# A change to a kernel

A Trainium2 kernel in raw Bass. Each change is traced through the code before it is run; then its result is given, and at the end why.

## The inputs

From the reference program:

~~~python
D_MODEL = 1024
BATCH = 1
SEQ = 2048
DEPTH = 1
DEC_BATCH = 8
DEC_SEQ = 4
PAST_LEN = 8192
PAGE_SIZE = 128
HEAD_DIM = 64
MIX_WIDTH = D_MODEL
N_HEADS_SB = (MIX_WIDTH // HEAD_DIM) // 2
N_HEADS_DIL = MIX_WIDTH // HEAD_DIM - N_HEADS_SB
W_SB = N_HEADS_SB * HEAD_DIM
W_DIL = N_HEADS_DIL * HEAD_DIM
DILATIONS = ((128, 1), (512, 4), (2048, 16))
W_MAX = max(w for w, _ in DILATIONS)
ROT_DIM = HEAD_DIM // 4
ROPE_THETA = 500000.0
Q_BLOCK = 128
PLE_DIM = 256
SB_BIAS_INIT = -8.0
EPS = 1e-6
kernel_name = "hymba_stickbreak_dilated_decoder_step"
_drawn_inputs = setup_inputs
def setup_inputs(seed: int = 0) -> dict:
    key = jax.random.key(seed)
    ks = jax.random.split(key, 24)
    f32 = jnp.float32
    n_pages = PAST_LEN // PAGE_SIZE
    n_used = DEC_BATCH * n_pages
    n_phys = n_used + max(1, n_used // 4)
    n_buf = min(W_MAX, PAST_LEN)
    nrm = lambda k, shp, sc=1.0: jax.random.normal(k, shp, f32) * sc
    page_table = jax.random.permutation(ks[0], n_phys)[:n_used].reshape(DEC_BATCH, n_pages).astype(jnp.int32)
    return {
        "x_prompt": nrm(ks[1], (BATCH, SEQ, D_MODEL)),
        "x_sample": nrm(ks[2], (DEC_BATCH, DEC_SEQ, D_MODEL)),
        "cache_k_sb": nrm(ks[3], (DEPTH, n_phys, PAGE_SIZE, N_HEADS_SB, HEAD_DIM)),
        "cache_v_sb": nrm(ks[4], (DEPTH, n_phys, PAGE_SIZE, N_HEADS_SB, HEAD_DIM)),
        "cache_k_win": nrm(ks[5], (DEPTH, DEC_BATCH, n_buf, N_HEADS_DIL, HEAD_DIM)),
        "cache_v_win": nrm(ks[6], (DEPTH, DEC_BATCH, n_buf, N_HEADS_DIL, HEAD_DIM)),
        "page_table": page_table,
        "p_prompt": nrm(ks[7], (DEPTH, BATCH, SEQ, PLE_DIM)),
        "p_sample": nrm(ks[8], (DEPTH, DEC_BATCH, DEC_SEQ, PLE_DIM)),
        "attn_norm": 1.0 + nrm(ks[9], (DEPTH, D_MODEL), 0.02),
        "w_in": nrm(ks[10], (DEPTH, D_MODEL, 4 * MIX_WIDTH), D_MODEL ** -0.5),
        "sb_bias": SB_BIAS_INIT + nrm(ks[18], (DEPTH, N_HEADS_SB), 0.1),
        "q_norm_dil": 1.0 + nrm(ks[11], (DEPTH, HEAD_DIM), 0.02),
        "k_norm_dil": 1.0 + nrm(ks[12], (DEPTH, HEAD_DIM), 0.02),
        "out_norm_sb": 1.0 + nrm(ks[13], (DEPTH, W_SB), 0.02),
        "out_norm_dil": 1.0 + nrm(ks[14], (DEPTH, W_DIL), 0.02),
        "w_out": nrm(ks[15], (DEPTH, MIX_WIDTH, D_MODEL), MIX_WIDTH ** -0.5),
        "w_ple": nrm(ks[16], (DEPTH, PLE_DIM, D_MODEL), PLE_DIM ** -0.5),
        "w_ple_gate": nrm(ks[17], (DEPTH, D_MODEL, D_MODEL), D_MODEL ** -0.5),
    }
def setup_inputs(seed=0):
    import zlib
    import numpy as np
    out = dict(_drawn_inputs(seed))
    spreads = {}
    factors = {'attn_norm': 2.82,
     'q_norm_dil': 8.0,
     'k_norm_dil': 3.121,
     'out_norm_sb': 8.0,
     'out_norm_dil': 8.0}
    for name, (base, spread) in spreads.items():
        noise = np.random.default_rng([zlib.crc32(name.encode()), seed]).standard_normal(out[name].shape)
        drawn = base * np.exp(spread * noise) if base else spread * noise
        out[name] = __import__('jax').numpy.asarray(drawn.astype(out[name].dtype))
    for name, factor in factors.items():
        out[name] = (out[name] * factor).astype(out[name].dtype)
    return out
~~~

## The kernel

This version passes the check below. Parts that the changes do not touch are left out, as marked.

~~~python
import math
import concourse.bass as bass
from concourse import mybir
from contextlib import ExitStack
F32 = mybir.dt.float32
F32R = mybir.dt.float32r
I32 = mybir.dt.int32
ALU = mybir.AluOpType
ACT = mybir.ActivationFunctionType
AX = mybir.AxisListType
P = 128
D = 1024
# ... lines 13 to 23 left out
KC = D // P
# ... lines 25 to 40 left out
    def sem(self, name):
        self.used.append(self.nc.alloc_semaphore(name=f"{self.tag}_{name}"))
        return self.used[-1]
# ... lines 44 to 54 left out
def hold(eng, sem, value):
    eng.wait_ge(sem, value)
    if not isinstance(value, int):
        eng.sem_inc(TICK[0], 1)
TICK = [None]
def steps(eng, body):
    for item in (0, 1, 2):
        body(item, item % 2, item // 2)
    with eng.Fori(1, TILES // 2 - 1) as o:
# ... lines 64 to 73 left out
def load_prompt_quarter(sp, t, held, p, Q, loaded):
    qk_in = held[:, :].rearrange("p (a n d) -> p a n d", a=2, d=P)
    tiles = slice(Q * TILES // 4, (Q + 1) * TILES // 4)
    for i, src in enumerate((t["q_sb"], flat(t["k_sb_p"]))):
        rows = src.rearrange("(n p) c -> p n c", p=P)
        sp.dma_start(qk_in[:, i, tiles, :], rows[:, tiles, p * P:(p + 1) * P]).then_inc(loaded[Q], 16)
def project(nc, t, half, held, ahead_loaded, pair_loaded):
# ... lines 81 to 86 left out
    with ctx:
        m = Mem(nc, ctx, f"proj{half}")
        w_hi = m.sb("w_hi", [P, KC, GROUPS * W], F32R)
        w_lo = m.sb("w_lo", [P, KC, GROUPS * W], F32R)
        xT_hi = m.sb("xT_hi", [P, 2, KC, P], F32R)
        xT_lo = m.sb("xT_lo", [P, 2, KC, P], F32R)
        out = m.sb("out", [P, 2, GROUPS * W])
        g_attn = m.sb("g_attn", [P, KC])
# ... lines 95 to 109 left out
        w_hi_done = m.sem("w_hi_done")
        w_split = m.sem("w_split")
# ... lines 112 to 134 left out
        stage = out[:, :, :].rearrange("p a (b d) -> p (a b) d", d=D)
# ... lines 136 to 153 left out
        def room(c):
            return next_rows[:, c, :] if c < AHEAD else stage[:, c % 4, :]
        def loaded(eng, c):
            if c < AHEAD:
                eng.wait_ge(ahead_loaded[c], 16)
            else:
                eng.wait_ge(w_loaded[c % 4], 16 * ((c - AHEAD) // 4 + 1))
        def kept(item, slot):
            n = rows_of(item)
            by_chunk = "p (c r) -> p c r"
            hi, lo, scale = t["xT_hi"][bass.ts(item, P), :], t["xT_lo"][bass.ts(item, P), :], t["x_scale"][bass.ts(item, P), :]
            return ((xT_hi[:, slot, :, 0:n].bitcast(F32), hi.rearrange(by_chunk, r=P)[:, :, 0:n]),
                    (xT_lo[:, slot, :, 0:n].bitcast(F32), lo.rearrange(by_chunk, r=P)[:, :, 0:n]),
# ... lines 167 to 169 left out
        def _(sp):
# ... lines 171 to 181 left out
            for c in range(AHEAD, 2 * KC):
                if c >= AHEAD + 4:
                    hold(sp, w_split, c - 3)
# ... lines 185 to 271 left out
        def _(dve):
            dve.wait_ge(norm_loaded, 16)
            def split(c):
                k, cols = c // 2, slice((c % 2) * D, (c % 2 + 1) * D)
                dve.wait_ge(w_hi_done, c + 1)
                nc.vector.scalar_tensor_tensor(out=w_lo[:, k, cols], in0=room(c), scalar=g_attn[:, k:k + 1],
                                               in1=w_hi[:, k, cols].bitcast(F32), op0=ALU.mult,
                                               op1=ALU.subtract).then_inc(w_split, 1)
            def low_parts(item, slot, use):
# ... lines 281 to 283 left out
                for b in range(2):
                    dve.wait_ge(hi_done, 2 * item + b + 1)
                    src = ps_T[:, b, :].rearrange("p (c r) -> p c r", r=P)[:, :, 0:n]
                    nc.vector.tensor_tensor(xT_lo[:, slot, 4 * b:4 * b + 4, 0:n], src,
                                            xT_hi[:, slot, 4 * b:4 * b + 4, 0:n].bitcast(F32),
                                            ALU.subtract).then_inc(lo_done, 1)
            def norm_rotate(item, slot, use):
# ... lines 291 to 312 left out
                nc.vector.tensor_tensor(x1, rt[0:n, 0], rt[0:n, 1], ALU.subtract).then_inc(qk_step, 1)
# ... lines 314 to 319 left out
            split(0)
            split(1)
            if not mixer_b:
                low_parts(0, 0, 0)
            for c in range(2, 2 * KC):
                split(c)
# ... lines 326 to 331 left out
        def _(act):
            load_exp_ln_table(nc, act)
            act.wait_ge(norm_loaded, 16)
            def high_w(c):
                k, cols = c // 2, slice((c % 2) * D, (c % 2 + 1) * D)
                loaded(act, c)
                nc.scalar.activation(w_hi[:, k, cols], room(c), ACT.Copy, scale=g_attn[:, k:k + 1]) \
                    .then_inc(w_hi_done, 1)
            def high_parts(item, slot, use):
# ... lines 341 to 346 left out
                for b in range(2):
                    act.wait_ge(x_turned, 2 * item + b + 1)
                    src = ps_T[:, b, :].rearrange("p (c r) -> p c r", r=P)[:, :, 0:n]
                    nc.scalar.activation(xT_hi[:, slot, 4 * b:4 * b + 4, 0:n], src, ACT.Copy).then_inc(hi_done, 1)
# ... lines 351 to 376 left out
            for c in range(2, 2 * KC):
# ... lines 378 to 380 left out
        def _(pe):
# ... lines 382 to 392 left out
            def body(item, slot, use):
# ... lines 394 to 398 left out
                if first(item):
                    for k in range(KC):
                        pe.wait_ge(w_split, 2 * k + 2)
                        for g in range(GROUPS):
# ... lines 403 to 407 left out
                            mm = nc.tensor.matmul(ps_G[0:n, g, :], xT_lo[:, slot, k, 0:n], w_hi[:, k, cols],
                                                  start=False, stop=(k == KC - 1))
                            if k == KC - 1:
# ... lines 411 to 414 left out
                for g in range(GROUPS):
                    if not first(item):
                        pe.wait_ge(evacuated, GROUPS * item - GROUPS + g + 1)
                    for k in range(KC):
# ... lines 419 to 423 left out
                        mm = nc.tensor.matmul(ps_G[0:n, g, :], xT_lo[:, slot, k, 0:n], w_hi[:, k, cols],
                                              start=False, stop=(k == KC - 1))
# ... lines 426 to 432 left out
def stick_breaking_prompt(nc, t, held, pair_loaded, dil_qk_loaded):
# ... lines 434 to 454 left out
    def scaled_to(g):
        return g + 1 - NQ * (g // NP) - sum(x[2] == 0 for x in STEPS[:g % NP + 1])
    def totals_to(g):
        return g + 1 - NQ * (g // NP) - sum(x[1] == 0 for x in STEPS[:g % NP + 1])
# ... lines 459 to 482 left out
    with ctx:
# ... lines 484 to 502 left out
        sp_ = m.sb("sp", [P, 3, 2, 512])
# ... lines 504 to 540 left out
        def wait_free(eng, g):
            if g < ZS:
                if g > 0:
                    eng.wait_ge(turn_lo, g)
                return
            eng.wait_ge(a_done, g - ZS + 1)
# ... lines 547 to 589 left out
        def _(dve):
# ... lines 591 to 599 left out
            nc.vector.tensor_tensor(bias_lo[:, :], bias[:, :], bias_hi[:, :].bitcast(F32), ALU.subtract).then_inc(set_up, 1)
# ... lines 601 to 608 left out
            def first_fill(n):
                dve.wait_ge(turn_hi, n + 1)
                cols = slice(n * 512, (n + 1) * 512)
                nc.vector.tensor_tensor(T_lo[:, 0, :, cols], Z[:, n + 1, :, :], T_hi[:, 0, :, cols].bitcast(F32),
                                        ALU.subtract).then_inc(turn_lo, 1)
            def fill(g):
# ... lines 615 to 617 left out
                nc.vector.tensor_tensor(T_lo[:, p % 2, :, cols], Z[:, z(g), :, fill_cols(g)],
                                        T_hi[:, p % 2, :, cols].bitcast(F32), ALU.subtract).then_inc(turn_lo, 1)
# ... lines 620 to 629 left out
            def low(g, h):
                c, b = first_col(g), g % 2
                dve.wait_ge(hi_done, 2 * g + h + 1)
                nc.vector.tensor_tensor(sp_lo[:, b, h, c:512], sp_[:, g % 3, h, c:512],
                                        sp_hi[:, b, h, c:512].bitcast(F32), ALU.subtract).then_inc(lo_done, 1)
# ... lines 635 to 832 left out
def load_dilated_qk(sp, t, buf, p, loaded):
    view = buf[:, :].rearrange("p (a n d) -> p a n d", a=2, d=P)
    for i, src in enumerate((t["q_dl"], flat(t["k_win_p"]))):
        sp.dma_start(view[:, i, :, :], src.rearrange("(n p) c -> p n c", p=P)[:, :, p * P:(p + 1) * P]).then_inc(loaded, 16)
# ... lines 837 to 846 left out
def load_paged_constants(sp, t, held, loaded):
# ... lines 848 to 851 left out
    for name, src in (("ident", "ident"), ("own", "own_head4"), ("pick", "pick4"), ("newer", "newer"), ("every", "every"),
                      ("spread", "spread"), ("fresh", "fresh")):
        sp.dma_start(v[name], t[src]).then_inc(loaded, 16)
# ... lines 855 to 858 left out
def dilated_prompt(nc, t, held, dil_qk_loaded, paged_loaded):
# ... lines 860 to 869 left out
    GROUPS = sum(CLOSES)
# ... lines 871 to 881 left out
    def group(g):
        return GROUPS * (g // NI) + sum(CLOSES[:g % NI])
    def opens(g):
        return g % NI == 0 or CLOSES[g % NI - 1]
    def fill_of(g):
        return sum(not c for c in CLOSES[:g % NI])
    def branch(g):
        return NB * (g // NI) + ITEMS[g % NI][0]
    def branch_end(b):
        return NI * (b // NB) + sum(x[0] <= b % NB for x in ITEMS)
# ... lines 892 to 895 left out
    def dmas_to(b):
        return sum(DILS[e % NB] for e in range(b % 2, b + 1, 2))
    def short(g):
        return ITEMS[g % NI][0] == 2
    def shorts(g):
        return sum(short(e) for e in range(g + 1))
    ctx = ExitStack()
    with ctx:
# ... lines 904 to 979 left out
        def _(pool):
            def finish_lse(b):
                pool.wait_ge(ln_done, b + 1)
                nc.gpsimd.tensor_tensor(lse[:, b % 2, :, :], lse[:, b % 2, :, :], keep[:, b % 2, 0, :, :],
                                        ALU.subtract).then_inc(lse_done, 1)
# ... lines 985 to 1030 left out
        def _(dve):
# ... lines 1032 to 1035 left out
            def low(p, f, src):
                dve.wait_ge(turn_hi, FILLS * p + f + 1)
                cols = slice((f % 4) * 512, (f % 4 + 1) * 512)
                nc.vector.tensor_tensor(T_lo[:, p % 2, f // 4, cols], src, T_hi[:, p % 2, f // 4, cols].bitcast(F32),
                                        ALU.subtract).then_inc(turn_lo, 1)
# ... lines 1041 to 1105 left out
        def _(act):
            load_exp_ln_table(nc, act)
            def high(p, f, src):
                act.wait_ge(turned, FILLS * p + f + 1)
                nc.scalar.activation(T_hi[:, p % 2, f // 4, (f % 4) * 512:(f % 4 + 1) * 512], src, ACT.Copy).then_inc(turn_hi, 1)
# ... lines 1111 to 1157 left out
        def _(pe):
# ... lines 1159 to 1172 left out
            def score(g):
# ... lines 1174 to 1183 left out
                hi, lo = (D_hi, D_lo) if br == 1 else (T_hi[:, u, :, :], T_lo[:, u, :, :])
# ... lines 1185 to 1189 left out
                for n, (x, pos, head) in enumerate(blocks(g)):
# ... lines 1191 to 1193 left out
                    for c, (qt, kt) in enumerate(((hi, hi), (lo, hi), (hi, lo))):
# ... lines 1195 to 1253 left out
def stick_breaking_sample(nc, t, held, paged_loaded):
# ... lines 1255 to 1266 left out
    with ctx:
# ... lines 1268 to 1288 left out
        sp_ = m.sb("sp", [P, CK])
# ... lines 1290 to 1368 left out
        def _(dve):
# ... lines 1370 to 1407 left out
            nc.vector.tensor_tensor(an[:, :, :], zn[:, :, :], Sn[:, :, ::-1], ALU.subtract).then_inc(n_step, 1)
# ... lines 1409 to 1444 left out
            def argument(n):
# ... lines 1446 to 1449 left out
                nc.vector.scalar_tensor_tensor(out=a[:, :], in0=Z[:, :], scalar=shift[:, 0:1], in1=S[:, ::-1],
                                               op0=ALU.add, op1=ALU.subtract).then_inc(arg_done, 1)
# ... lines 1452 to 1636 left out
def dilated_sample(nc, t):
# ... lines 1638 to 1644 left out
    with ctx:
# ... lines 1646 to 1700 left out
        def chunk(src, b, c):
            if c == 0:
                return src[b, WIN - 512:WIN, :].rearrange("(n p) c -> p n c", p=P)
            return src[b].rearrange("(p r) c -> p r c", r=16)[:, 0:DEC_S, :]
# ... lines 1705 to 1733 left out
        def keys_to_sbuf(eng, copy, which, st, c):
            for e in range(E):
                for n in range(NA):
                    tt = tile_of(st, c, e, n)
                    if tt % 2 == which:
                        eng.wait_ge(turned, tt + 1)
                        if st > 0:
                            eng.wait_ge(scored, 2 * (st - 1) + c + 1)
# ... lines 1742 to 1787 left out
        def _(act):
            load_exp_ln_table(nc, act)
            def plain(out, src):
                return nc.scalar.activation(out, src, ACT.Copy)
# ... lines 1792 to 1851 left out
                nc.tensor.transpose(ps_T[0:DEC_S, 2, 0:P], s[:, 1024:KEYS], ident[:, :]).then_inc(p_turned, 1)
            def weigh(st):
                for x in range(2):
                    pe.wait_ge(p_copied[x], st + 1)
                pe.wait_ge(v_new_loaded, 16 * (st + 1))
                if st > 0:
                    pe.wait_ge(o_masked, st)
                for e in range(E):
                    nc.tensor.matmul(O[e * C:(e + 1) * C, :], pT_new[:, e * C:(e + 1) * C], v_new[:, e, :], start=True,
                                     stop=False)
                for x in range(NT):
                    if x % NA == 0:
                        pe.wait_ge(v_loaded[x // NA], 16 * E * (st + 1))
                    for e in range(E):
                        mm = nc.tensor.matmul(O[e * C:(e + 1) * C, :], pT[:, x, e * C:(e + 1) * C],
                                              v_in[:, x // NA, e, x % NA, :], start=False, stop=(x == NT - 1))
                mm.then_inc(av_done, 1)
                pe.wait_ge(o_masked, st + 1)
                if st > 0:
                    pe.wait_ge(row_copied, st)
                nc.tensor.matmul(R[0:E * DEC_S, :], pick[:, :], o_own[:, :], start=True, stop=True).then_inc(picked, 1)
            for st in range(STEPS):
                for c in range(2):
                    turn_keys(st, c)
                    score(st, c)
                turn_weights(st)
                weigh(st)
def merge(nc, t):
    PC = PLE // P
    N = TILES + 1
    ctx = ExitStack()
    with ctx:
        m = Mem(nc, ctx, "merge")
        wo_hi, wo_lo = (m.sb(f"wo_{x}", [P, KC, D], F32R) for x in ("hi", "lo"))
        wg_hi, wg_lo = (m.sb(f"wg_{x}", [P, KC, D], F32R) for x in ("hi", "lo"))
        wp_hi, wp_lo = (m.sb(f"wp_{x}", [P, PC, D], F32R) for x in ("hi", "lo"))
        yT_hi, yT_lo = (m.sb(f"yT_{x}", [P, KC, P], F32R) for x in ("hi", "lo"))
        xT_hi, xT_lo = (m.sb(f"xT_{x}", [P, KC, P], F32R) for x in ("hi", "lo"))
        pT_hi, pT_lo = (m.sb(f"pT_{x}", [P, PC, P], F32R) for x in ("hi", "lo"))
        x = m.sb("x", [P, 2, D])
        y = m.sb("y", [P, D])
        out = m.sb("out", [P, D])
        z = m.sb("z", [P, 2, D])
        o = m.sb("o", [P, 2, 4, W])
        lse = m.sb("lse", [P, 2, 3, H])
        top = m.sb("top", [P, H])
        share = m.sb("share", [P, 3, H])
        total = m.sb("total", [P, H])
        p_in = m.sb("p_in", [P, 2, PLE])
        junk = m.sb("junk", [P, W])
        stat = m.sb("stat", [P, 3, 2])
        mhalf = m.sb("mhalf", [P, 2])
        g_out = m.sb("g_out", [P, KC])
        ident = m.sb("ident", [P, P])
        T = m.ps("T", [P, 2, 512])
        Out = m.ps("Out", [P, 2, 512])
        Gate = m.ps("Gate", [P, 2, 512])
        Ple = m.ps("Ple", [P, 2, 512])
        consts = m.sem("consts")
        mhalf_set = m.sem("mhalf_set")
# ... lines 1912 to 1917 stand in the diff
        share_step = m.sem("share_step")
        share_exp = m.sem("share_exp")
        z_exp = m.sem("z_exp")
        silu_step = m.sem("silu_step")
        squared = m.sem("squared")
        mean_done = m.sem("mean_done")
        rms_done = m.sem("rms_done")
        y_done = m.sem("y_done")
        y_turned, y_hi, y_split = m.sem("y_turned"), m.sem("y_hi"), m.sem("y_split")
        x1_turned, x1_hi, x1_split = m.sem("x1_turned"), m.sem("x1_hi"), m.sem("x1_split")
        p_turned, p_hi, p_split = m.sem("p_turned"), m.sem("p_hi"), m.sem("p_split")
        out_done = m.sem("out_done")
        x1_done = m.sem("x1_done")
        gate_done = m.sem("gate_done")
        gate_exp = m.sem("gate_exp")
        gate_ln = m.sem("gate_ln")
        gate_sig = m.sem("gate_sig")
        ple_done = m.sem("ple_done")
        final_step = m.sem("final_step")
        stored = m.sem("stored")
        SH, FS = 10, 4
        def rows_of(i):
            return NS if i == 0 else P
        sets = [(t["w_out"][0], wo_hi, wo_lo, k) for k in range(KC)] \
            + [(t["w_ple_gate"][0], wg_hi, wg_lo, k) for k in range(KC)] \
            + [(t["w_ple"][0], wp_hi, wp_lo, k) for k in range(PC)]
        NW = len(sets)
        def piece(s, g):
            return o[:, s, 2 * g:2 * g + 2, :].rearrange("p b c -> p (b c)")
        rooms = [z[:, 1, :], piece(1, 0), piece(1, 1), out[:, :], x[:, 1, :], piece(0, 0), piece(0, 1), z[:, 0, :]]
        room_of = [0, 1, 2] + [3, 4, 5, 6, 7] * 3
# ... lines 1949 to 1957 stand in the diff
        @block.sync
        def _(sp):
            sp.dma_start(ident[:, :], t["ident"][:, :]).then_inc(consts, 16)
            with nc.allow_non_contiguous_dma(reason="the 1024 weights of the norms, once"):
                for i, n in enumerate(("out_norm_sb", "out_norm_dil")):
                    sp.dma_start(g_out[:, 4 * i:4 * i + 4], t[n][0].rearrange("(c p) -> p c", p=P)).then_inc(consts, 16)
            def load_in(i):
                n, s = rows_of(i), i % 2
                rows = slice((i - 1) * P, i * P)
                if i == 0:
                    srcs = [t["o_sb_s"]] + [t["o_dl_s"]] * 3
                    zs, ls = [t["z_sb_s"], t["z_dl_s"]], t["lse_one"].rearrange("n (b h) -> n b h", h=H)
                else:
                    srcs = [t["o_sb"][rows, :]] + [t["o_dil"][br][rows, :] for br in range(3)]
                    zs = [t["z_sb"][rows, :], t["z_dl"][rows, :]]
                    ls = t["lse_dil"][:, rows, :].rearrange("b n h -> n b h")
                sp.dma_start(lse[0:n, s], ls).then_inc(in_loaded[s], 16)
                for g, src in enumerate(zs):
                    sp.dma_start(z[0:n, s, g * W:(g + 1) * W], src).then_inc(in_loaded[s], 16)
                for g, src in enumerate(srcs):
                    sp.dma_start(o[0:n, s, g, :], src).then_inc(in_loaded[s], 16)
            def load_x(i):
                n = rows_of(i)
                sp.dma_start(x[0:n, i % 2, :], x_s if i == 0 else t["x_prompt"][0][(i - 1) * P:i * P, :]) \
                    .then_inc(x_loaded[i % 2], 16)
            def load_p(i):
                n = rows_of(i)
                sp.dma_start(p_in[0:n, i % 2, :], p_s if i == 0 else t["p_prompt"][0, 0][(i - 1) * P:i * P, :]) \
                    .then_inc(p_loaded[i % 2], 16)
            def load_w(c):
                src, hi, lo, k = sets[c]
                sp.dma_start(stage[c], src[k * P:(k + 1) * P, :]).then_inc(w_loaded[room_of[c]], 16)
            load_in(0)
            for c in range(5):
                load_w(c)
            load_x(0)
            load_p(0)
            load_p(1)
# ... lines 1996 to 2009 stand in the diff
            for i in range(1, N + 2):
                if i >= 2:
                    sp.wait_ge(final_step, FS * (i - 2) + FS)
                    dst = y_s if i == 2 else t["y_prompt"][0][(i - 3) * P:(i - 2) * P, :]
                    sp.dma_start(dst, out[0:rows_of(i - 2), :]).then_inc(stored, 16)
                if 2 <= i < N:
                    load_x(i)
                if i + 1 < N:
                    sp.wait_ge(p_turned, i)
                    load_p(i + 1)
                if i + 3 < N:
                    sp.wait_ge(y_done, 2 * (i + 1) + 2)
                    load_in(i + 3)
            sp.wait_ge(stored, 16 * N)
        @block.gpsimd
        def _(pool):
            nc.gpsimd.memset(mhalf[:, :], -0.5).then_inc(mhalf_set, 1)
# ... lines 2027 to 2032 stand in the diff
                nc.gpsimd.tensor_scalar(stat[0:n, 1, :], stat[0:n, 0, :], 1.0 / W, EPS, ALU.mult, ALU.add) \
                    .then_inc(mean_done, 1)
                pool.wait_ge(mean_done, i + 1)
                nc.gpsimd.tensor_tensor(stat[0:n, 2, :], stat[0:n, 1, :], mhalf[0:n, :], ALU.pow).then_inc(rms_done, 1)
        @block.vector
        def _(dve):
            def split(c):
                src, hi, lo, k = sets[c]
                dve.wait_ge(w_hi_done, c + 1)
                if c < KC:
                    nc.vector.scalar_tensor_tensor(out=lo[:, k, :], in0=stage[c], scalar=g_out[:, k:k + 1],
                                                   in1=hi[:, k, :].bitcast(F32), op0=ALU.mult, op1=ALU.subtract) \
                        .then_inc(w_split, 1)
                else:
                    nc.vector.tensor_tensor(lo[:, k, :], stage[c], hi[:, k, :].bitcast(F32), ALU.subtract) \
                        .then_inc(w_split, 1)
            def prepare(i):
                n, s, sl = rows_of(i), SH * i, i % 2
                dve.wait_ge(in_loaded[sl], 16 * 7 * (i // 2 + 1))
                nc.vector.tensor_tensor(top[0:n], lse[0:n, sl, 0], lse[0:n, sl, 1], ALU.max).then_inc(share_step, 1)
                dve.wait_ge(share_step, s + 1)
                nc.vector.tensor_tensor(top[0:n], top[0:n], lse[0:n, sl, 2], ALU.max).then_inc(share_step, 1)
                dve.wait_ge(share_step, s + 2)
                nc.vector.tensor_tensor(share[0:n], lse[0:n, sl], top[0:n].unsqueeze(1).to_broadcast([n, 3, H]), ALU.subtract) \
                    .then_inc(share_step, 1)
                dve.wait_ge(z_exp, 3 * i + 1)
                nc.vector.tensor_scalar(y[0:n, :], y[0:n, :], BIG, None, ALU.min).then_inc(silu_step, 1)
                dve.wait_ge(share_exp, i + 1)
                nc.vector.tensor_tensor(total[0:n], share[0:n, 0], share[0:n, 1], ALU.add).then_inc(share_step, 1)
                dve.wait_ge(share_step, s + 4)
                nc.vector.tensor_tensor(total[0:n], total[0:n], share[0:n, 2], ALU.add).then_inc(share_step, 1)
                dve.wait_ge(share_step, s + 5)
                nc.vector.reciprocal(total[0:n], total[0:n]).then_inc(share_step, 1)
                dve.wait_ge(share_step, s + 6)
                nc.vector.tensor_tensor(share[0:n], share[0:n], total[0:n].unsqueeze(1).to_broadcast([n, 3, H]), ALU.mult) \
                    .then_inc(share_step, 1)
                dve.wait_ge(share_step, s + 7)
                branches = o[0:n, sl, 1:4, :].rearrange("p b (h d) -> p (b h) d", d=DH)
                nc.vector.tensor_tensor(branches, branches,
                                        share[0:n].rearrange("p b h -> p (b h)").unsqueeze(2).to_broadcast([n, 3 * H, DH]),
                                        ALU.mult).then_inc(share_step, 1)
                dve.wait_ge(share_step, s + 8)
                nc.vector.tensor_tensor(o[0:n, sl, 1, :], o[0:n, sl, 1, :], o[0:n, sl, 2, :], ALU.add).then_inc(share_step, 1)
                dve.wait_ge(share_step, s + 9)
                nc.vector.tensor_tensor(o[0:n, sl, 1, :], o[0:n, sl, 1, :], o[0:n, sl, 3, :], ALU.add).then_inc(share_step, 1)
                dve.wait_ge(z_exp, 3 * i + 2)
                nc.vector.scalar_tensor_tensor(out=y[0:n, :], in0=z[0:n, sl, :], scalar=-1.0, in1=y[0:n, :],
                                               op0=ALU.mult, op1=ALU.max).then_inc(silu_step, 1)
                dve.wait_ge(z_exp, 3 * i + 3)
                nc.vector.tensor_tensor(y[0:n, :], y[0:n, :], z[0:n, sl, :], ALU.mult).then_inc(silu_step, 1)
                dve.wait_ge(rms_done, i + 1)
                dve.wait_ge(silu_step, 3 * i + 3)
                for g in range(2):
                    cols = slice(g * W, (g + 1) * W)
                    nc.vector.scalar_tensor_tensor(out=y[0:n, cols], in0=o[0:n, sl, g, :], scalar=stat[0:n, 2, g:g + 1],
                                                   in1=y[0:n, cols], op0=ALU.mult, op1=ALU.mult).then_inc(y_done, 1)
            def low(i, hi, lo, hi_done, split_done):
                n = rows_of(i)
                for b in range(2):
                    dve.wait_ge(hi_done, 2 * i + b + 1)
                    src = T[:, b, :].rearrange("p (c r) -> p c r", r=P)[:, :, 0:n]
                    nc.vector.tensor_tensor(lo[:, 4 * b:4 * b + 4, 0:n], src, hi[:, 4 * b:4 * b + 4, 0:n].bitcast(F32),
                                            ALU.subtract).then_inc(split_done, 1)
            def low_p(i):
                n = rows_of(i)
                dve.wait_ge(p_hi, i + 1)
                src = T[:, 0, 0:PC * P].rearrange("p (c r) -> p c r", r=P)[:, :, 0:n]
                nc.vector.tensor_tensor(pT_lo[:, :, 0:n], src, pT_hi[:, :, 0:n].bitcast(F32), ALU.subtract).then_inc(p_split, 1)
            def residual(i):
                n = rows_of(i)
                dve.wait_ge(x_loaded[i % 2], 16 * (i // 2) + 16)
                for g in range(2):
                    dve.wait_ge(out_done, 2 * i + g + 1)
                    cols = slice(g * 512, (g + 1) * 512)
                    nc.vector.tensor_tensor(x[0:n, i % 2, cols], x[0:n, i % 2, cols], Out[0:n, g, :], ALU.add) \
                        .then_inc(x1_done, 1)
            def final_min(i):
                n = rows_of(i)
                dve.wait_ge(gate_exp, 2 * i + 2)
                nc.vector.tensor_scalar(out[0:n, :], out[0:n, :], BIG, None, ALU.min).then_inc(final_step, 1)
            def final_max(i):
                n = rows_of(i)
                dve.wait_ge(gate_ln, i + 1)
                nc.vector.scalar_tensor_tensor(out=out[0:n, :], in0=Gate[0:n, :, :].rearrange("p a c -> p (a c)"), scalar=-1.0,
                                               in1=out[0:n, :], op0=ALU.mult, op1=ALU.max).then_inc(final_step, 1)
            def final_sum(i):
                n = rows_of(i)
                dve.wait_ge(ple_done, i + 1)
                dve.wait_ge(gate_sig, i + 1)
                nc.vector.tensor_tensor(out[0:n, :], out[0:n, :], Ple[0:n, :, :].rearrange("p a c -> p (a c)"), ALU.mult) \
                    .then_inc(final_step, 1)
                dve.wait_ge(final_step, FS * i + 3)
                nc.vector.tensor_tensor(out[0:n, :], out[0:n, :], x[0:n, i % 2, :], ALU.add).then_inc(final_step, 1)
            prepare(0)
            for c in range(4):
                split(c)
            low(0, yT_hi, yT_lo, y_hi, y_split)
            for c in range(4, KC):
                split(c)
            prepare(1)
            for i in range(N + 2):
                if 0 <= i - 2:
                    final_min(i - 2)
                    final_max(i - 2)
                if 0 <= i - 1 < N:
                    low(i - 1, xT_hi, xT_lo, x1_hi, x1_split)
                if 0 <= i - 2:
                    final_sum(i - 2)
                if 0 <= i - 1 < N:
                    low_p(i - 1)
# ... lines 2143 to 2156 stand in the diff
                    prepare(i + 2)
        @block.scalar
        def _(act):
            load_exp_ln_table(nc, act)
            act.wait_ge(consts, 48)
            def high_w(c):
                src, hi, lo, k = sets[c]
                act.wait_ge(w_loaded[room_of[c]], 16 * uses_to(c))
                nc.scalar.activation(hi[:, k, :], stage[c], ACT.Copy,
                                     scale=g_out[:, k:k + 1] if c < KC else 1.0).then_inc(w_hi_done, 1)
            def prepare(i):
                n, sl = rows_of(i), i % 2
                act.wait_ge(in_loaded[sl], 16 * 7 * (i // 2 + 1))
                if i > 0:
                    act.wait_ge(y_turned, 2 * i)
                    act.wait_ge(squared, 2 * i)
                    act.wait_ge(mean_done, i)
                nc.scalar.activation(y[0:n, :], z[0:n, sl, :], ACT.Exp, scale=-1.0).then_inc(z_exp, 1)
                nc.scalar.activation(junk[0:n, :], o[0:n, sl, 0, :], ACT.Square, accum_out=stat[0:n, 0, 0:1]).then_inc(squared, 1)
                act.wait_ge(share_step, SH * i + 3)
                nc.scalar.activation(share[0:n], share[0:n], ACT.Exp).then_inc(share_exp, 1)
                act.wait_ge(silu_step, 3 * i + 1)
                nc.scalar.activation(y[0:n, :], y[0:n, :], ACT.Ln, bias=1.0).then_inc(z_exp, 1)
                act.wait_ge(share_step, SH * i + 10)
                act.wait_ge(squared, 2 * i + 1)
                nc.scalar.activation(junk[0:n, :], o[0:n, sl, 1, :], ACT.Square, accum_out=stat[0:n, 0, 1:2]).then_inc(squared, 1)
                act.wait_ge(silu_step, 3 * i + 2)
                nc.scalar.activation(y[0:n, :], y[0:n, :], ACT.Exp, scale=-1.0).then_inc(z_exp, 1)
            def high(i, hi, hi_done, turned):
                n = rows_of(i)
                for b in range(2):
                    act.wait_ge(turned, 2 * i + b + 1)
                    src = T[:, b, :].rearrange("p (c r) -> p c r", r=P)[:, :, 0:n]
                    nc.scalar.activation(hi[:, 4 * b:4 * b + 4, 0:n], src, ACT.Copy).then_inc(hi_done, 1)
            def high_p(i):
                n = rows_of(i)
                act.wait_ge(p_turned, i + 1)
                src = T[:, 0, 0:PC * P].rearrange("p (c r) -> p c r", r=P)[:, :, 0:n]
                nc.scalar.activation(pT_hi[:, :, 0:n], src, ACT.Copy).then_inc(p_hi, 1)
            def gate_in(i):
                n = rows_of(i)
                if i > 0:
                    act.wait_ge(stored, 16 * i)
                else:
                    act.wait_ge(w_split, NW)
                for g in range(2):
                    act.wait_ge(gate_done, 2 * i + g + 1)
                    nc.scalar.activation(out[0:n, g * 512:(g + 1) * 512], Gate[0:n, g, :], ACT.Exp, scale=-1.0) \
                        .then_inc(gate_exp, 1)
            def gate_log(i):
                n = rows_of(i)
                act.wait_ge(final_step, FS * i + 1)
                nc.scalar.activation(out[0:n, :], out[0:n, :], ACT.Ln, bias=1.0).then_inc(gate_ln, 1)
            def gate_out(i):
                n = rows_of(i)
                act.wait_ge(final_step, FS * i + 2)
                nc.scalar.activation(out[0:n, :], out[0:n, :], ACT.Exp, scale=-1.0).then_inc(gate_sig, 1)
            prepare(0)
            for c in range(4):
                high_w(c)
            high(0, yT_hi, y_hi, y_turned)
            for c in range(4, KC):
                high_w(c)
            prepare(1)
            for i in range(N + 2):
                if 0 <= i - 2:
                    gate_log(i - 2)
                if 0 <= i - 1 < N:
                    high(i - 1, xT_hi, x1_hi, x1_turned)
                if 0 <= i - 2:
                    gate_out(i - 2)
                if 0 <= i - 1 < N:
                    high_p(i - 1)
                if i == 0:
                    for c in range(KC, KC + 2):
                        high_w(c)
                if i == 1:
                    prepare(2)
                if i + 1 < N:
                    high(i + 1, yT_hi, y_hi, y_turned)
                if i == 0:
                    for c in range(KC + 2, NW):
                        high_w(c)
                if 0 < i < N - 2:
                    prepare(i + 2)
                if 0 <= i - 1 < N:
                    gate_in(i - 1)
        @block.tensor
        def _(pe):
            def split_product(dst, n, xh, xl, wh, wl, chunks, g, split_from=None):
# ... lines 2247 to 2253 stand in the diff
                return mm
            def turn(src, n, b, chunks, turned):
                for c in range(chunks):
                    k = 4 * b + c
                    tr = nc.tensor.transpose(T[:, b, c * P:c * P + n], src[:, k * P:(k + 1) * P], ident[0:n, 0:n])
                tr.then_inc(turned, 1)
            def turn_y(i):
                n = rows_of(i)
                for b in range(2):
                    pe.wait_ge(y_done, 2 * i + b + 1)
                    if i == 1:
                        pe.wait_ge(y_split, b + 1)
                    elif i > 1:
                        if b == 0:
                            pe.wait_ge(p_split, i - 1)
                        else:
                            pe.wait_ge(x1_split, 2 * i - 2)
                    turn(y[0:n, :], n, b, 4, y_turned)
            def turn_x1(i):
                n = rows_of(i)
                pe.wait_ge(x1_done, 2 * i + 2)
                for b in range(2):
                    if i + 1 < N:
                        pe.wait_ge(y_split, 2 * i + 3 + b)
                    elif b == 0:
                        pe.wait_ge(p_split, i)
                    else:
                        pe.wait_ge(x1_split, 2 * i)
                    turn(x[0:n, i % 2, :], n, b, 4, x1_turned)
            def turn_p(i):
                n = rows_of(i)
                pe.wait_ge(p_loaded[i % 2], 16 * (i // 2) + 16)
                pe.wait_ge(x1_split, 2 * i + 1)
                turn(p_in[0:n, i % 2, :], n, 0, PC, p_turned)
            def project_out(i, g):
                n = rows_of(i)
                if g == 0:
                    pe.wait_ge(y_split, 2 * i + 2)
                if i > 0:
                    pe.wait_ge(x1_done, 2 * i - 1 + g)
                split_product(Out, n, yT_hi, yT_lo, wo_hi, wo_lo, KC, g, 0 if i == 0 and g == 0 else None).then_inc(out_done, 1)
            def gate_ple(i):
                n = rows_of(i)
                pe.wait_ge(x1_split, 2 * i + 2)
                if i > 0:
                    pe.wait_ge(final_step, FS * i - 2)
                for g in range(2):
                    split_product(Gate, n, xT_hi, xT_lo, wg_hi, wg_lo, KC, g, KC if i == 0 and g == 0 else None) \
# ... lines 2302 to 2308 stand in the diff
                    mm = split_product(Ple, n, pT_hi, pT_lo, wp_hi, wp_lo, PC, g)
                mm.then_inc(ple_done, 1)
            pe.wait_ge(consts, 48)
            turn_y(0)
            for i in range(N + 1):
                if i >= 1:
                    turn_x1(i - 1)
                if i < N:
                    project_out(i, 0)
                if i >= 1:
                    turn_p(i - 1)
                if i < N:
                    project_out(i, 1)
                if i + 1 < N:
                    turn_y(i + 1)
                if i >= 1:
                    gate_ple(i - 1)
def build(nc, t):
    for name, shape in (("q_sb", [SEQ, W]), ("z_sb", [SEQ, W]), ("q_dl", [SEQ, W]), ("z_dl", [SEQ, W]),
                        ("q_sb_s", [NS, W]), ("z_sb_s", [NS, W]), ("q_dl_s", [NS, W]), ("z_dl_s", [NS, W]),
                        ("o_sb", [SEQ, W]), ("o_dil", [3, SEQ, W]), ("lse_dil", [3, SEQ, H]),
                        ("o_sb_s", [NS, W]), ("o_dl_s", [NS, W]),
                        ("xT_hi", [(TILES + 1) * P, D]), ("xT_lo", [(TILES + 1) * P, D]),
                        ("x_scale", [(TILES + 1) * P, 1])):
        t[name] = nc.dram_tensor(f"scratch_{name}", shape, F32).ap()
    with nc.semaphore("tick") as tick:
        TICK[0] = tick
        ahead_loaded = [nc.alloc_semaphore(name=f"ahead_loaded{c}") for c in range(4)]
        pair_loaded = [nc.alloc_semaphore(name=f"pair_loaded{x}") for x in range(4)]
        dil_qk_loaded = nc.alloc_semaphore(name="dil_qk_loaded")
        paged_loaded = nc.alloc_semaphore(name="paged_loaded")
        with nc.sbuf_tensor("held", [P, 2 * TILES * P], F32) as held:
            project(nc, t, 0, held, ahead_loaded, pair_loaded)
            project(nc, t, 1, held, ahead_loaded, pair_loaded)
            stick_breaking_prompt(nc, t, held, pair_loaded, dil_qk_loaded)
            dilated_prompt(nc, t, held, dil_qk_loaded, paged_loaded)
            stick_breaking_sample(nc, t, held, paged_loaded)
        nc.clear_and_free_semaphores([dil_qk_loaded, paged_loaded] + ahead_loaded + pair_loaded)
        nc.all_engine_barrier()
        dilated_sample(nc, t)
        merge(nc, t)
INPUTS = ["x_prompt", "x_sample", "cache_k_sb", "cache_v_sb", "cache_k_win", "cache_v_win", "page_table",
          "p_prompt", "p_sample", "attn_norm", "w_in", "sb_bias", "q_norm_dil", "k_norm_dil", "out_norm_sb",
          "out_norm_dil", "w_out", "w_ple", "w_ple_gate"]
OUTPUTS = [("y_prompt", (1, SEQ, D)), ("y_sample", (DEC_B, DEC_S, D)),
           ("k_sb_p", (1, 1, SEQ, H, DH)), ("v_sb_p", (1, 1, SEQ, H, DH)),
           ("k_sb_s", (1, DEC_B, DEC_S, H, DH)), ("v_sb_s", (1, DEC_B, DEC_S, H, DH)),
           ("k_win_p", (1, 1, SEQ, H, DH)), ("v_win_p", (1, 1, SEQ, H, DH)),
           ("k_win_s", (1, DEC_B, WIN, H, DH)), ("v_win_s", (1, DEC_B, WIN, H, DH))]
def shape_constants():
    import numpy as np
    f32 = np.float32
    k, q = np.arange(P)[:, None], np.arange(P)[None, :]
    inv = np.power(f32(500000.0), -(np.arange(ROT // 2, dtype=f32) * f32(2.0) / f32(ROT))).astype(f32)
    pos = np.concatenate([np.resize(PAGES * PAGE + np.arange(DEC_S), P), np.arange(SEQ)]).astype(f32)
    ang = (pos[:, None] * inv[None, :]).astype(f32)
    rope = np.concatenate([np.cos(ang), np.sin(ang)], 1).astype(f32).reshape(TILES + 1, P, ROT)
    out = {"ident": np.eye(P, dtype=f32), "rope": rope}
    out["suffix"] = np.stack([-(k >= q).astype(f32), -np.ones((P, P), f32)])
    q, k = np.arange(P)[:, None], np.arange(P)[None, :]
    own = np.where(k <= q, 0.0, NEG)
    before = np.where(k >= q, 0.0, NEG)
# ... lines 2371 to 2413 left out
~~~

## The check

Each version is built for the chip and then run in the instruction-level simulator with its race detector on. The run must end, and the outputs must be finite and agree with the reference within bounds. A version can fail by a data race, a semaphore race, a deadlock, NaN or inf, wrong values, a read of memory that it has not written, or a refusal by the build. The simulator fills memory that was never written with NaN and refuses most reads of bytes that still belong to an earlier tile.

## Change 1, to the kernel above

~~~diff
--- before.py
+++ after.py
@@ -1912,6 +1912,7 @@
         w_loaded = m.sems("w_loaded", 8)
         w_hi_done = m.sem("w_hi_done")
         w_split = m.sem("w_split")
+        w_split_pool = m.sem("w_split_pool")
         in_loaded = m.sems("in_loaded", 2)
         x_loaded = m.sems("x_loaded", 2)
         p_loaded = m.sems("p_loaded", 2)
@@ -1949,9 +1950,16 @@
         stage = [rooms[r] for r in room_of]
         def uses_to(c):
             return room_of[:c + 1].count(room_of[c])
-        def split_before(c):
-            earlier = [e for e in range(c) if room_of[e] == room_of[c]]
-            return earlier[-1] + 1 if earlier else 0
+        def on_pool(c):
+            return c > KC and c % 2 == 1
+        def wait_split(eng, c):
+            n = sum(on_pool(e) for e in range(c + 1))
+            if on_pool(c):
+                eng.wait_ge(w_split_pool, n)
+            else:
+                eng.wait_ge(w_split, c + 1 - n)
+        def user_before(c):
+            return max(e for e in range(c) if room_of[e] == room_of[c])
         x_s, p_s = t["x_sample"].rearrange("b s d -> (b s) d"), t["p_sample"][0].rearrange("b s d -> (b s) d")
         y_s = t["y_sample"].rearrange("b s d -> (b s) d")
         block = ctx.enter_context(nc.Block())
@@ -1996,14 +2004,15 @@
             sp.wait_ge(y_done, 2)
             for c in range(5, KC):
                 load_w(c)
-            sp.wait_ge(w_split, 3)
+            wait_split(sp, 2)
             load_in(1)
             for c in range(KC, NW):
-                sp.wait_ge(w_split, split_before(c))
+                wait_split(sp, user_before(c))
                 load_w(c)
-            sp.wait_ge(w_split, 15)
+            wait_split(sp, 14)
             load_x(1)
-            sp.wait_ge(w_split, NW)
+            for c in range(15, NW):
+                wait_split(sp, c)
             load_in(2)
             sp.wait_ge(y_done, 4)
             load_in(3)
@@ -2027,6 +2036,13 @@
             pool.wait_ge(mhalf_set, 1)
             for i in range(N):
                 n = rows_of(i)
+                if i == 2:
+                    for c in range(KC, NW):
+                        if on_pool(c):
+                            src, hi, lo, k = sets[c]
+                            pool.wait_ge(w_hi_done, c + 1)
+                            nc.gpsimd.tensor_tensor(lo[:, k, :], stage[c], hi[:, k, :].bitcast(F32), ALU.subtract) \
+                                .then_inc(w_split_pool, 1)
                 pool.wait_ge(squared, 2 * i + 2)
                 if i > 0:
                     pool.wait_ge(y_done, 2 * i)
@@ -2143,14 +2159,16 @@
                 if i == 0:
                     residual(0)
                     for c in range(KC, KC + 2):
-                        split(c)
+                        if not on_pool(c):
+                            split(c)
                 if i == 1:
                     prepare(2)
                 if i + 1 < N:
                     low(i + 1, yT_hi, yT_lo, y_hi, y_split)
                 if i == 0:
                     for c in range(KC + 2, NW):
-                        split(c)
+                        if not on_pool(c):
+                            split(c)
                 if 0 < i < N:
                     residual(i)
                 if 0 < i < N - 2:
@@ -2247,7 +2265,7 @@
                 cols = slice(g * 512, (g + 1) * 512)
                 for k in range(chunks):
                     if split_from is not None:
-                        pe.wait_ge(w_split, split_from + k + 1)
+                        wait_split(pe, split_from + k)
                     nc.tensor.matmul(dst[0:n, g, :], xh[:, k, 0:n], wh[:, k, cols], start=(k == 0), stop=False)
                     nc.tensor.matmul(dst[0:n, g, :], xh[:, k, 0:n], wl[:, k, cols], start=False, stop=False)
                     mm = nc.tensor.matmul(dst[0:n, g, :], xl[:, k, 0:n], wh[:, k, cols], start=False, stop=(k == chunks - 1))
@@ -2302,7 +2320,8 @@
                         .then_inc(gate_done, 1)
                 pe.wait_ge(p_split, i + 1)
                 if i == 0:
-                    pe.wait_ge(w_split, NW)
+                    for c in range(2 * KC, NW):
+                        wait_split(pe, c)
                 if i > 0:
                     pe.wait_ge(final_step, FS * i - 1)
                 for g in range(2):
~~~

### Trace

1. The diff, hunk by hunk.
- 1912: adds semaphore `w_split_pool` in `merge`.
- 1949: removes `split_before`; adds `on_pool`, `wait_split` and `user_before`.
- 1996 (sync): waits before `load_in(1)`, `load_w(8..17)`, `load_x(1)` and `load_in(2)` become `wait_split`.
- 2027 (pool): at `i == 2`, `tensor_tensor` subtracts for the pool chunks, reading `stage[c]` and `hi`, writing `lo`, incrementing `w_split_pool`.
- 2143 (vector): pool chunks skipped in the two split loops from KC upward.
- 2247 (tensor): the per-chunk wait becomes `wait_split(pe, split_from + k)`.
- 2302 (tensor): the wait before Ple becomes `wait_split` for c = 16 and 17.

2. The constants. `KC = D // P` = 8. The `w_ple` source has 256 rows, so PC = 2. `sets` holds 8 + 8 + 2 = 18 entries, so NW = 18. The prompt has 2048 rows, TILES = 16 and N = 17. `on_pool(c)` is `c > KC and c % 2 == 1`, giving 9, 11, 13, 15, 17: five chunks. Thirteen remain on the vector engine: 0 to 8, 10, 12, 14, 16.

3. Does `wait_split` compute the right count? For a vector chunk it waits for `c + 1 - n`, n being the pool chunks at or below c. For c = 8 that is 9; c = 10, 11 - 1 = 10; c = 12, 13 - 2 = 11; c = 14, 15 - 3 = 12; c = 16, 17 - 4 = 13. The vector engine splits in exactly that order, so the k-th increment matches. For pool chunks 9, 11, 13, 15, 17 it waits for 1 to 5 in the pool's loop order. Each semaphore has one incrementing engine, and increments sit on the computing instructions, so the counts denote finished splits.

4. Are staging rooms reused safely? `room_of` is 0, 1, 2, then 3 to 7 three times. Chunks 8 to 12 follow 3 to 7, and 13 to 17 follow 8 to 12. `user_before(13)` = 8, wait `w_split` 9. For 14 it is 9, wait `w_split_pool` 1. For 15 it is 10, `w_split` 10. For 16 it is 11, `w_split_pool` 2. For 17 it is 12, `w_split` 11. Each load follows the split that last read its room, and that split itself waited for `w_hi_done`, so the scalar read is finished too.

5. The loads that reclaim rooms. `load_in(1)` takes rooms 0 to 2 (`z[:, 1]` and the two pieces of `o[:, 1]`), last used by chunks 0 to 2; `wait_split(sp, 2)` is `w_split` 3. `load_x(1)` takes room 4, last used by 14; the wait is `w_split` 12. `load_in(2)` takes rooms 5, 6, 7, last used by 15, 16, 17; the loop waits for pool 4, `w_split` 13, pool 5. All three are covered.

6. Can the pool reach its splits? It first does i = 0 and i = 1. At i = 1 it needs `squared` 4 and `y_done` 2. `squared` 4 comes from the scalar `prepare(0)` and `prepare(1)`, both before its main loop, and `y_done` 2 from the vector `prepare(0)`. `prepare(1)` needs `load_in(1)`, which needs only `w_split` 3. At i = 2 the splits precede `squared` 6, so they do not depend on `prepare(2)`, whose input load waits for them. The scalar engine does `high_w(8..17)` in its i = 0 trip. That possible cycle is avoided.

7. Is the pool instruction legal? Its inputs and output are SBUF tensors: `stage[c]` is a view of `out`, `x`, `o` or `z`, and `lo` and `hi` are `m.sb` tensors. No PSUM is involved, which GpSimd could not touch. Each Q7 core works its own partitions and each `lo[:, k, :]` chunk is distinct, so consecutive pool splits share no written bytes. The Trainium skill ("GPSIMD Engine Reference") warns that consecutive Pool instructions are not a barrier between cores; nothing here reads a previous split's output on that engine.

8. Do the matmuls have their low parts? In `gate_ple(0)`, `split_product` with `split_from` = 8 waits for chunks 8 to 15 one at a time, and the Ple part waits for `w_split` 13 and then `w_split_pool` 5. All of `wl` is written before it is read.

9. Which waits still use the old total of `w_split`? Searching `merge`: the sync, tensor and Ple uses were rewritten. The scalar engine's `gate_in` was not: for i = 0 it still runs `act.wait_ge(w_split, NW)`. No hunk covers it. It guards `out` (room 3, last used by chunk 13) before the Exp writes there.

10. Can `w_split` reach 18? Only `split(c)` in the vector block increments it. The vector calls are 0 to 3, 4 to 7, then 8 in the first filtered loop (9 is skipped), then 10, 12, 14, 16. That is 4 + 4 + 1 + 4 = 13. The pool splits increment `w_split_pool` only. The value stops at 13, five short.

11. Following the stall. In the i = 1 trip, the scalar engine runs `high(0)` for x1, `high_p(0)`, `prepare(2)`, `high(2)` and `prepare(3)`, then `gate_in(0)`. The preceding items can be met: `load_in(2)` by step 5, `load_in(3)` after `y_done` 4, and `y_turned` 6 after the tensor engine's `turn_y(2)`. The scalar queue then blocks before any `gate_exp` increment. The vector engine enters its i = 2 trip and `final_min(0)` waits for `gate_exp` 2, never met. The sync engine at i = 2 waits for `final_step` 4, never met. The tensor engine's `gate_ple(1)` wants `final_step` 2 and cannot pass. No other engine can release the scalar wait.

12. Weighing. The staging reuse, new counts and pool operands hold on the printed lines, and no earlier race was found. The unmet `w_split` 18 in `gate_in(0)` does not depend on schedule, since the semaphore's total is 13. The forecast is a hang in `merge`, with the scalar engine stuck in `gate_in(0)`.

Verdict before the run: it deadlocks (chance of passing: 2 in 100).

### Result

The version deadlocked.

~~~text
DeadlockException: Deadlock detected!
simulate(): machine quiescent with 44 timeline(s) still parked — deadlock:
  core 0 I-28102: parked on SemWait { wait: SyncWait { sync_type: semaphore, id: 144, ant_name: Some("merge_final_step"), wait_mode: sem_ge_imm, wait_value: Some(4), wait_reg: None }, receive_overhead_ns: 0 }
  core 0 I-28309: parked on SemWait { wait: SyncWait { sync_type: semaphore, id: 124, ant_name: Some("merge_squared"), wait_mode: sem_ge_imm, wait_value: Some(10), wait_reg: None }, receive_overhead_ns: 8 }
  core 0 I-28550: parked on SemWait { wait: SyncWait { sync_type: semaphore, id: 140, ant_name: Some("merge_gate_exp"), wait_mode: sem_ge_imm, wait_value: Some(2), wait_reg: None }, receive_overhead_ns: 7 }
  core 0 I-29435: parked on SemWait { wait: SyncWait { sync_type: semaphore, id: 112, ant_name: Some("merge_w_split"), wait_mode: sem_ge_imm, wait_value: Some(18), wait_reg: None }, receive_overhead_ns: 4 }
  core 0 I-30205: parked on SemWait { wait: SyncWait { sync_type: semaphore, id: 133, ant_name: Some("merge_x1_split"), wait_mode: sem_ge_imm, wait_value: Some(3), wait_reg: None }, receive_overhead_ns: 29 }
[cut]
~~~

## Trying a fix

Steps 9 to 11 already found this fault: `merge_w_split` is parked at 18 in `gate_in(0)` while its total is 13. The waits on `merge_gate_exp` 2 and `merge_final_step` 4 follow. A repair must cover both counters; the message is cut.

~~~diff
--- before.py
+++ after.py
@@ -2217,5 +2217,6 @@
                     act.wait_ge(stored, 16 * i)
                 else:
-                    act.wait_ge(w_split, NW)
+                    for c in range(2 * KC, NW):
+                        wait_split(act, c)
                 for g in range(2):
                     act.wait_ge(gate_done, 2 * i + g + 1)
~~~

The loop waits for `w_split` 13 and `w_split_pool` 5, the full totals of both engines, so `out` is free of chunk 13. No new cycle appears: `load_in(2)` already waits for the same counts, and `prepare(2)` precedes `gate_in(0)`. The parked `squared` 10 places the pool well past its splits. No other printed wait uses the old total. What remains is a race or wrong value that the stall hid, which seems unlikely. Chance of passing: 93 in 100.

The patched version passed the check.

The run confirms that mending this one wait ends the hang; the patched version was not run on a chip. It cures the fault. "A repair must cover both counters" is false: `out` needs only chunk 13, which is `w_split_pool` 3. The wider wait gives up no overlap, because the scalar `prepare(2)` already waits for `load_in(2)`, which stands behind all the splits. The whole change is kept, and no other printed wait needs mending.

## Why change 1 failed

A wait for at least a count that exceeds the sum of all increments is never met. The rule comes from the code and the message. Before the change the vector engine made all 18 increments of one semaphore, so a wait for `NW` was both reachable and complete. A chip would hang too: the Trainium skill's page "Debugging Trainium Hangs" lists unsatisfiable semaphore waits as a cause (not run).

The trace in hindsight. The forecast before the first run was right. Steps 9 and 10 decided it, and both hold.

Step 11 is false where "The tensor engine's `gate_ple(1)` wants `final_step` 2 and cannot pass": that call is not reached. In trip i = 2 the engine parks earlier, in `turn_p(1)`, on `x1_split` 3, as the message shows. That increment comes from `low(1, ...)`, behind `final_min(0)`.

Step 6 is false in "needs only `w_split` 3": `load_in(1)` also stands behind `sp.wait_ge(y_done, 2)` on the sync queue. The vector `prepare(0)` supplies that, so no cycle arises.

The patched version leaves the rewritten counts and pool splits of steps 3 to 8 unchanged, and its pass shows that the stall hid no race or wrong value there that the simulator's check finds.

To carry over. When some of a semaphore's increments move to another semaphore, list every wait on the old one on all engines, including waits that no hunk touches. Compare each value with the number of increments that remain, and check that a value which can still be reached still stands for the work that the waiter needs.
